# A change to a kernel

A Trainium2 kernel in Tile. Each change is traced through the code before it is run; then its result is given, and at the end why.

## The inputs

From the reference program:

~~~python
D_MODEL = 1024
BATCH = 1
SEQ = 1024
DEPTH = 1
DEC_BATCH = 8
DEC_SEQ = 8
PAST_LEN = 4096
PAGE_SIZE = 128
POOL_WINDOWS = (2, 4, 8, 16)
N_POOL_GROUPS = len(POOL_WINDOWS)
POOL_WIDTH = D_MODEL // 2
POOL_GROUP_DIM = POOL_WIDTH // N_POOL_GROUPS
POOL_STATE = max(POOL_WINDOWS) - 1
ATTN_PATTERNS = ((128, 1), (512, 4), (2048, 16))
N_ATTN_GROUPS = len(ATTN_PATTERNS)
HEAD_DIM = 64
HEADS_PER_GROUP = 4
N_HEADS = N_ATTN_GROUPS * HEADS_PER_GROUP
QKV_WIDTH = N_HEADS * HEAD_DIM
ATTN_OUT_WIDTH = HEADS_PER_GROUP * HEAD_DIM
GATE_WIDTH = D_MODEL
IN_SPLITS = (POOL_WIDTH, POOL_WIDTH + QKV_WIDTH, POOL_WIDTH + 2 * QKV_WIDTH,
             POOL_WIDTH + 3 * QKV_WIDTH, POOL_WIDTH + 3 * QKV_WIDTH + GATE_WIDTH)
IN_WIDTH = POOL_WIDTH + 3 * QKV_WIDTH + 2 * GATE_WIDTH
D_FF = 4 * D_MODEL
QBLOCK = 128
EPS = 1e-6
F32 = jnp.float32
kernel_name = 'gated_pool_dilated_attn_decoder_step'
_drawn_inputs = setup_inputs
def setup_inputs(seed: int = 0) -> dict:
    key = jax.random.key(seed)
    ks = jax.random.split(key, 20)
    nrm = lambda k, shape, sc: jax.random.normal(k, shape, F32) * sc
    return {
        'x_prompt': nrm(ks[0], (BATCH, SEQ, D_MODEL), 1.0),
        'x_sample': nrm(ks[1], (DEC_BATCH, DEC_SEQ, D_MODEL), 1.0),
        'state_pool': nrm(ks[2], (DEPTH, DEC_BATCH, POOL_STATE, POOL_WIDTH), 1.0),
        'cache_kv1': nrm(ks[3], (DEPTH, DEC_BATCH, min(ATTN_PATTERNS[0][0], PAST_LEN), 2, HEADS_PER_GROUP, HEAD_DIM), 1.0),
        'cache_kv2': nrm(ks[4], (DEPTH, DEC_BATCH, min(ATTN_PATTERNS[1][0], PAST_LEN), 2, HEADS_PER_GROUP, HEAD_DIM), 1.0),
        'cache_kv3': nrm(ks[5], (DEPTH, DEC_BATCH, min(ATTN_PATTERNS[2][0], PAST_LEN), 2, HEADS_PER_GROUP, HEAD_DIM), 1.0),
        'ln1': 1.0 + nrm(ks[6], (DEPTH, D_MODEL), 0.02),
        'w_in': nrm(ks[7], (DEPTH, D_MODEL, IN_WIDTH), D_MODEL ** -0.5),
        'q_norm': 1.0 + nrm(ks[8], (DEPTH, N_HEADS, HEAD_DIM), 0.02),
        'k_norm': 1.0 + nrm(ks[9], (DEPTH, N_HEADS, HEAD_DIM), 0.02),
        'pool_lin': nrm(ks[10], (DEPTH, N_POOL_GROUPS, POOL_GROUP_DIM, POOL_GROUP_DIM), POOL_GROUP_DIM ** -0.5),
        'pool_scale': 1.0 + nrm(ks[11], (DEPTH, POOL_WIDTH), 0.02),
        'w_pa': nrm(ks[12], (DEPTH, POOL_WIDTH, D_MODEL), POOL_WIDTH ** -0.5),
        'w_pb': nrm(ks[13], (DEPTH, ATTN_OUT_WIDTH, D_MODEL), ATTN_OUT_WIDTH ** -0.5),
        'w_o': nrm(ks[14], (DEPTH, D_MODEL, D_MODEL), D_MODEL ** -0.5),
        'ln2': 1.0 + nrm(ks[15], (DEPTH, D_MODEL), 0.02),
        'w_up': nrm(ks[16], (DEPTH, D_MODEL, D_FF), D_MODEL ** -0.5),
        'w_down': nrm(ks[17], (DEPTH, D_FF, D_MODEL), D_FF ** -0.5),
    }
def setup_inputs(seed=0):
    import zlib
    import numpy as np
    out = dict(_drawn_inputs(seed))
    spreads = {}
    factors = {'ln1': 2.726, 'q_norm': 8.0, 'k_norm': 3.852, 'pool_scale': 5.874, 'ln2': 9.881}
    for name, (base, spread) in spreads.items():
        noise = np.random.default_rng([zlib.crc32(name.encode()), seed]).standard_normal(out[name].shape)
        drawn = base * np.exp(spread * noise) if base else spread * noise
        out[name] = __import__('jax').numpy.asarray(drawn.astype(out[name].dtype))
    for name, factor in factors.items():
        out[name] = (out[name] * factor).astype(out[name].dtype)
    return out
~~~

## The kernel

This version passes the check below. Parts that the changes do not touch are left out, as marked.

~~~python
from contextlib import ExitStack
import concourse.bass as bass
import concourse.tile as tile
from concourse import mybir
from concourse._compat import with_exitstack
F32 = mybir.dt.float32
F32R = mybir.dt.float32r
AF = mybir.ActivationFunctionType
ALU = mybir.AluOpType
AX = mybir.AxisListType
PSUM = bass.MemoryType.PSUM
DRAM = bass.MemoryType.DRAM
P = 128
D = 1024
SEQ = 1024
NB, NT = 8, 8
TOK = SEQ + NB * NT
KD = D // P
CH = 384
CHUNKS = ((0, 384), (384, 384), (768, 320))
EPS = 1e-6
NEG = -1.0e30
WIN = (128, 512, 2048)
DIL = (1, 4, 16)
HD = 64
KPC = 4
# ... lines 27 to 33 stand in the diff
    v_, s_, g_, t_ = nc.vector, nc.scalar, nc.gpsimd, nc.tensor
    dma = nc.sync.dma_start
    dma_st = nc.sync.dma_start
    def pool(name, bufs=1, **kw):
        return ctx.enter_context(tc.tile_pool(name=name, bufs=bufs, **kw))
    turn = {}
    def rr(p, shape, dt, name, tag, bufs):
        n = turn[p, tag] = turn.get((p, tag), -1) + 1
        return p.tile(shape, dt, name=name, tag=f"{tag}.{n % bufs}", bufs=1)
    cp = pool("const")
# ... lines 44 to 64 left out
    actp = acts.enter_context(tc.tile_pool(name="act", bufs=1, side="right"))
    act_t = [actp.tile([P, KD, TOK], F32R, name=f"act{hl}") for hl in range(2)]
    act = [[t[:, k, :] for k in range(KD)] for t in act_t]
    act4 = [[t[:, k, :].rearrange("p (r l) -> p r l", r=4) for k in range(KD)] for t in act_t]
    R4 = TOK // 4
    def part4(c):
        return slice(CHUNKS[c][0] // 4, (CHUNKS[c][0] + CHUNKS[c][1]) // 4)
    def pieces(c):
        c0, n = CHUNKS[c]
        for q in range(4):
            a, b = max(c0, q * R4), min(c0 + n, (q + 1) * R4)
            if a < b:
                yield slice(a - c0, b - c0), slice(a, b), slice(4 * (a - q * R4) + q, 4 * (b - 1 - q * R4) + q + 1, 4)
# ... lines 78 to 85 left out
    def split(dst_hi, dst_lo, src):
        ins = s_.activation(dst_hi, src, AF.Copy)
        v_.tensor_tensor(dst_lo, src, dst_hi.bitcast(F32), op=ALU.subtract)
        return ins
    def fetch(src, name, a):
        raw = rr(wp, [P, 512], F32, name=f"raw_{name}_{a}", tag="raw", bufs=3)
        dma(raw, src[:, a:a + 512])
        return raw
    coming_up = []
    def ask_ahead():
        for p in coming_up[:3]:
            if p["raw"] is None:
                p["raw"] = fetch(p["src"], p["name"], p["a"])
    def line_up(src, name, *after):
        wt = places[:, place[0] % 3]
        place[0] += 1
        for a, key in zip(range(0, src.shape[1], 512), after):
            coming_up.append(dict(src=src, name=name, a=a, key=key, wt=wt, raw=None))
        ask_ahead()
        return wt
    def feed():
        while coming_up and coming_up[0]["key"] in ends_of:
            p = coming_up.pop(0)
            cs = slice(p["a"], p["a"] + 512)
            ins = split(p["wt"][:, 0, cs], p["wt"][:, 1, cs], p["raw"])
            behind_pe(ins, ends_of[p["key"]])
            if p["a"] + 512 == p["src"].shape[1]:
                throttle.append(ins)
            ask_ahead()
    def panel(src, name, between=None, after=None):
        n = src.shape[1]
        wt = places[:, place[0] % 3]
        place[0] += 1
        for a in range(0, n, 512):
            raw = fetch(src, name, a)
            if between is not None:
                between(a // 512)
            ins = split(wt[:, 0, a:a + 512], wt[:, 1, a:a + 512], raw)
            if after is not None:
                behind_pe(ins, after[a // 512])
        throttle.append(ins)
        return wt
    def by_k(wt, kb=KD):
# ... lines 129 to 134 left out
    def gemm(out, n_k, lhs, rhs, by_k=False, middle=None):
# ... lines 136 to 139 left out
        for j, (a, b, k) in enumerate(terms):
            last_mm[0] = t_.matmul(out, lhs(a, k), rhs(b, k), start=(j == 0), stop=(j == len(terms) - 1))
            if middle and j == len(terms) // 2 - 1:
                middle()
    dp = pool("dram", space=DRAM)
    o_d = [None] + [dp.tile([P, 4, 2, R4 - 16], F32, name=f"o_d{g}") for g in (1, 2)]
    st_d = [None] + [dp.tile([SEQ, 8], F32, name=f"st_d{g}") for g in (1, 2)]
    amix_d = dp.tile([P, 4, 4, R4], F32, name="amix_d")
    attn_d = dp.tile([P, 2, 4, R4], F32, name="attn_d")
    mix_d = [dp.tile([P, 2, 6, CH], F32, name=f"mix_d{c}") for c in range(3)]
    r_d = dp.tile([TOK], F32, name="r_d")
# ... lines 151 to 156 stand in the diff
    acc_p = accs.enter_context(tc.tile_pool(name="acc", bufs=1, space=PSUM))
    spare, held = [0], [0]
    def bank(name):
        held[0] = (held[0] + 1) % 4
        return acc_p.tile([P, 512], F32, name=name, tag=f"acc.{held[0]}", bufs=1)
    def short(name):
        spare[0] = (spare[0] + 1) % 4
        if spare[0] == 4:
            return acc_p.tile([P, 512], F32, name=name, tag="acc.3", bufs=1)
# ... lines 166 to 170 left out
    def spread(dg, r, c, out):
        n = CHUNKS[c][1]
        v_.tensor_tensor(dg, ident.unsqueeze(1).to_broadcast([P, 3, P]),
                         r[:, 3 * c:3 * c + 3].unsqueeze(2).to_broadcast([P, 3, P]), op=ALU.mult)
        t_.matmul(out[:, :n], ones, dg.rearrange("p b t -> p (b t)")[:, :n], start=True, stop=True)
    ctx.enter_context(tc.manual_schedule(engines={mybir.EngineType.PE}))
    pb, pb2, psm, psm2 = ExitStack(), ExitStack(), ExitStack(), ExitStack()
    pa, px, pam = ExitStack(), ExitStack(), ExitStack()
    xp = pa.enter_context(tc.tile_pool(name="pooling", bufs=1, side="right", reuse_waits="tile"))
    ap0 = pb.enter_context(tc.tile_pool(name="att0", bufs=1, reuse_waits="tile"))
    xq = px.enter_context(tc.tile_pool(name="xp", bufs=1, reuse_waits="tile"))
# ... lines 182 to 185 left out
    ps = px.enter_context(tc.tile_pool(name="ps_a", bufs=1, space=PSUM))
    rb_s = xp.tile([P, TOK], F32, name="rb_s")
    smp_t = ap0.tile([P, KD, 2 * NS], F32R, name="smp_t", tag="smp")
    def sample_rows():
        for s in range(2):
            for k in range(KD):
                behind_pe(v_.tensor_copy(smp_t[:, k, s * NS:(s + 1) * NS].rearrange("p (l r) -> p l r", r=4),
                                         act4[s][k][:, :, SEQ // 4:].bitcast(F32).rearrange("p r l -> p l r")))
    xs = {}
    def load_x(c, j):
        c0, n = CHUNKS[c]
        x = rr(xq, [P, 2, CH], F32, name=f"xs{c}_{j}", tag="xs", bufs=12)
        if c + j == 0:
            dma(x[:, 0, :n], i["xT"][:, 0, c0:c0 + n])
            dma(cols, i["cols"])
        else:
            dma(x[:, :, :n], i["xT"][:, 2 * j:2 * j + 2, c0:c0 + n])
        xs[c, "t", j] = x[:, :, :n]
        for k in range(2):
            xs[c, 2 * j + k] = x[:, k, :n]
    def square_x(c):
        t = [xs[c, "t", j] for j in range(4)]
        for j in (3, 0, 1, 2):
            behind_pe(s_.activation(t[j], t[j], AF.Square))
        for j in range(3):
            g_.tensor_tensor(t[3], t[3], t[j], op=ALU.add)
    def split_x(c, k):
        c0, n = CHUNKS[c]
        hi, lo = (act4[s][k][:, :, part4(c)] for s in range(2))
        x = xs[c, k].rearrange("p (l r) -> p r l", r=4)
        s_.activation(hi, x, AF.Copy, scale=ln1[:, k:k + 1])
        v_.scalar_tensor_tensor(lo, x, ln1[:, k:k + 1], hi.bitcast(F32), op0=ALU.mult, op1=ALU.subtract)
    def first(j):
        if j:
            load_x(0, j)
        else:
            dma(xs[0, 1], i["xT"][:, 1, :CH])
# ... lines 223 to 227 left out
    def pool_input(ja, wt, c, middle=None):
        c0, n = CHUNKS[c]
        pts = [acc_tile(f"a{2 * ja + m}_{c}") for m in range(2)]
        for k in range(0, KD, 2):
            for p, (a, b) in enumerate(PASSES):
                for m in range(2):
                    for kk in (k, k + 1):
                        last_mm[0] = t_.matmul(
                            pts[m][:, :n], wt[:, a, kk, m * P:(m + 1) * P], act4[b][kk][:, :, part4(c)],
                            start=(p == 0 and kk == 0), stop=(p == 2 and kk == KD - 1))
# ... lines 238 to 240 left out
    def pool_evac(ja, c, pts):
        c0, n = CHUNKS[c]
        for m in range(2):
            ext = exts[2 * ja + m]
            npr = min(n, SEQ - c0)
            s_.copy(ext[:, 15 + c0:15 + c0 + npr].rearrange("p (l r) -> p l r", r=4),
                    from4(pts[m][:, :n])[:, :npr // 4])
            if npr < n:
                new = from4(pts[m][:, :n])[:, npr // 4:].rearrange("p (t q) r -> p q r t", q=2)
                for q in range(2):
                    s_.copy(ext[:, L:].rearrange("p (b t) -> p b t", b=NB)[:, 4 * q:4 * q + 4, 15:], new[:, q])
# ... lines 252 to 255 left out
    for _ in range(12):
# ... lines 257 to 259 left out
    def x_sums(c):
        n = CHUNKS[c][1]
        rt = [rr(ps, [P, 1], F32, name=f"rt{c}_{b}", tag="rt", bufs=3) for b in range(3)]
        for b in range(3):
            w = min(P, n - b * P)
            for k in range(2):
                t_.matmul(rt[b][:w], xs[c, 6 + k][:, b * P:b * P + w], ones[:, :1], start=(k == 0), stop=(k == 1))
        for b in range(3):
            w = min(P, n - b * P)
            col = slice(3 * c + b, 3 * c + b + 1)
            v_.tensor_scalar(xms[:w, col], rt[b][:w], 1.0 / D, EPS, op0=ALU.mult, op1=ALU.add)
            g_.tensor_tensor(rtok[0][:w, col], xms[:w, col], mhalf[:w, :1], op=ALU.pow)
            v_.tensor_scalar(xeps[0][:w, col], xms[:w, col], EPS, None, op0=ALU.mult)
    def x_spread(c):
# ... lines 274 to 276 left out
        s_.copy(as4(rb_s)[:, :, part4(c)], bc[:, :n].rearrange("p (l q) -> p q l", q=4))
    def by_residue():
# ... lines 279 to 281 left out
        for g, w in ((2, 16), (1, 32)):
# ... lines 283 to 291 left out
            v_.tensor_tensor(mv, X.to_broadcast([P, 8, w]), run.unsqueeze(1).to_broadcast([P, 8, w]), op=ALU.mult)
            moves.append((g, n, mv, to))
        yield
        for g, n, mv, to in moves:
# ... lines 296 to 300 left out
            g_.tensor_tensor(rtok[g][:, :8], xg, mhalf, op=ALU.pow)
            v_.tensor_scalar(xeps[g][:, :8], xg, EPS, None, op0=ALU.mult)
    v_.memset(rtok[0], 0.0)
    for c in range(3):
# ... lines 305 to 311 left out
        if c < 2:
            for k in range(KD):
# ... lines 314 to 318 left out
    dma(cst, i["consts"])
    v_.tensor_scalar(wqs, wqc, HD ** -0.5, None, op0=ALU.mult)
    dma(states, i["stateT"].rearrange("g p b t -> p g (b t)"))
    kn = win("kn")[:, :P]
    for g in range(3):
        dma(kn[2 * g:2 * g + 2], i["qk_norm"][g, 1].rearrange("(j d) -> j d", j=2))
    open_ext(2)
    open_ext(3)
    for c in range(3):
# ... lines 328 to 331 left out
        if c == 1:
# ... lines 333 to 335 left out
            v_.tensor_tensor(wqk, wqs, wk, op=ALU.mult)
# ... lines 337 to 339 left out
    later = []
    def soon(*fs):
        if fs:
            later.append(lambda: (fs[0](), soon(*fs[1:])))
    def flush():
        while later:
            later.pop(0)()
    soon(lambda: next(moving, None), lambda: x_spread(0), lambda: x_spread(1), lambda: x_spread(2),
         lambda: dma_st(r_d.unsqueeze(0), rb_s[:1]))
    def pooling(g, res):
# ... lines 350 to 353 left out
        behind_pe(s_.copy(smp[:, :, :15], old))
        behind_pe(v_.tensor_tensor(run, run, as4(rb_s)[:, :, :SEQ // 4], op=ALU.mult))
        for q in range(2):
            new = smp[:, 4 * q:4 * q + 4, 15:]
            v_.tensor_tensor(new, new, as4(rb_s)[:, :, SEQ // 4 + q::2], op=ALU.mult)
        cur, w = ext, 1
        for st in range(g + 1):
            yield
            if st == 0:
                behind_pe(s_.copy(ends[:, g], ext[:, SEQ:SEQ + 15]))
                behind_pe(s_.copy(old, smp[:, :, 8:]))
            nxt = win(f"win{g}_{st}")
            lo = 2 * w - 1
            behind_pe(v_.tensor_tensor(nxt[:, lo:], cur[:, lo:], cur[:, lo - w:LS - w], op=ALU.add))
# ... lines 368 to 371 left out
        behind_pe(v_.tensor_tensor(fx[:, :w - 1], ssum[:, :w - 1], icnt[:, :w - 1], op=ALU.mult))
        v_.tensor_tensor(a[:, :w - 1], fx[:, :w - 1], a[:, :w - 1], op=ALU.subtract)
        v_.scalar_tensor_tensor(a[:, w - 1:], ssum[:, w - 1:], 1.0 / w, a[:, w - 1:], op0=ALU.mult, op1=ALU.subtract)
# ... lines 375 to 401 left out
    ap1 = pb.enter_context(tc.tile_pool(name="att1", bufs=1, reuse_waits="tile"))
    ap = pb.enter_context(tc.tile_pool(name="att", bufs=1, reuse_waits="tile"))
    ps = pb.enter_context(tc.tile_pool(name="ps_b", bufs=1, space=PSUM, reuse_waits="tile"))
    amp = pam.enter_context(tc.tile_pool(name="amix", bufs=1, reuse_waits="tile"))
    lin = amp.tile([P, 4, P], F32, name="lin")
    dma(lin, i["lin"])
    active, waiting, cool = [], [], [0]
# ... lines 409 to 419 left out
    def step():
# ... lines 421 to 430 left out
        if waiting and cool[0] <= 0:
            r = waiting.pop(0)
# ... lines 433 to 439 left out
        return qk, rr(ap, [P, 256], F32, name=f"v{name}", tag="v", bufs=4)
# ... lines 441 to 451 left out
        for s, copy in ((1, s_.copy), (0, v_.tensor_copy)):
# ... lines 453 to 457 left out
    def qkv_part(g, wts, blk, name, tiles, js, middle=None):
# ... lines 459 to 463 left out
        js = sorted(js, key=lambda j: wts[j])
        N = 256 * len(js)
        at = places[:, wts[js[0]]:wts[js[-1]] + 1:max(1, wts[js[-1]] - wts[js[0]])]
# ... lines 467 to 483 left out
        if js[0] < 2:
            ms = rr(ap1, [P, 8], F32, name=f"ms{name}_{js[0]}", tag="ms", bufs=4)
            r = rr(ap1, [P, 8], F32, name=f"mr{name}_{js[0]}", tag="mr", bufs=4)
            H = 4 * len(js)
# ... lines 488 to 507 left out
    def transposed(g, src, name, dst, w, n=P):
# ... lines 509 to 514 left out
    def attention(g, b, keys, qT, name):
# ... lines 516 to 520 left out
        for hp in range(2):
            for j, (kT, _) in enumerate(keys):
                for e in range(2):
                    rows = slice(e * HD, (e + 1) * HD)
# ... lines 525 to 575 left out
        v_.tensor_tensor(e, over(mm), nm, op=ALU.subtract)
        s_.activation(e, e, AF.Exp)
        v_.tensor_tensor(w, e, den, op=ALU.mult)
        v_.tensor_reduce(mm, w.rearrange("p b g h -> p b h g"), axis=AX.X, op=ALU.add)
        v_.reciprocal(mm, mm)
        v_.tensor_tensor(w, e, over(mm), op=ALU.mult)
# ... lines 582 to 587 left out
        v_.tensor_tensor(oc[0], oc[0], oc[1], op=ALU.add)
        v_.tensor_tensor(oc[0], oc[0], oc[2], op=ALU.add)
# ... lines 590 to 598 left out
        for _ in range(3 if u == 3 else 2):
# ... lines 600 to 618 left out
    kept = {}
# ... lines 620 to 627 left out
        kept[g, b] = (qkT, vt)
        yield
        start(attend_rest(g, b), (g, b))
    def attend_rest(g, b):
# ... lines 632 to 639 left out
        if g:
            if b % 2:
                behind_pe(dma_st(o_d[g][:, b // 2].rearrange("p j l -> p (j l)"), oc))
            if b == 7:
                if g == 2:
                    src, dst = sta[2].rearrange("p r c -> p (r c)"), st_d[2].rearrange("(l r) c -> l (r c)", r=8)
                else:
                    src, dst = sta[1].rearrange("p (x q) c -> p x (q c)", x=2), st_d[1].rearrange("(x l q) c -> l x (q c)", x=2, q=4)
# ... lines 648 to 656 left out
    def piece(kv, j, name):
        t = rr(sp1, [P, KPC, 256], F32, name=f"pc{name}", tag="pc", bufs=2)
        src = i["cache_kv3"]
# ... lines 660 to 664 left out
    def sample_own_keys(qs):
        g = 2
        sc = sp1.tile([P, 65, 4], F32, name="sc", tag="sc")
        js = range(0, 64, KPC)
# ... lines 669 to 685 left out
        v_.tensor_tensor(sc, sc, nm.unsqueeze(1).to_broadcast([P, 65, 4]), op=ALU.add)
# ... lines 687 to 707 left out
    def sample_shared_keys(g, qk, vt):
# ... lines 709 to 731 left out
        def prepare(n):
# ... lines 733 to 740 left out
            for h in range(4):
                rows = slice((h % 2) * HD, (h % 2 + 1) * HD)
# ... lines 743 to 847 left out
        for _ in range(8 if g else 2):
# ... lines 849 to 852 left out
        for _ in range(3):
# ... lines 854 to 873 left out
        v_.tensor_tensor(e, e, mm.unsqueeze(1).to_broadcast([P, 3, 4]), op=ALU.mult)
# ... lines 875 to 891 left out
    def sample_block(g, b, qk, vt):
        rows = o[f"kv{g + 1}_sample"][WIN[g] - NT:].rearrange("t b c -> (t b) c")
        new = new_d.rearrange("t b c -> (t b) c")
        for dst, src in ((rows[:, :256], qk[:64, 256:]), (rows[:, 256:], vt[:64])) + (
                () if g < 2 else ((new[:, :512], qk[:64]), (new[:, 512:], vt[:64]))):
            soon(lambda dst=dst, src=src: behind_pe(dma_st(dst, src)))
        if g < 2:
            start(sample_shared_keys(g, qk, vt), (g, "s"), now=True)
    def prompt_block(g, b, qk, vt):
# ... lines 901 to 908 left out
        if dst is not None:
            kw = rr(ap, [P, 256], F32, name=f"kw{g}_{b}", tag="kw", bufs=1)
            behind_pe(v_.tensor_tensor(kw, qk[:, 256:], wrow, op=ALU.mult))
            soon(lambda: (behind_pe(dma_st(dst[:, :256], kw)), behind_pe(dma_st(dst[:, 256:], vt))))
        start(attend(g, b, qk, vt), (g, "in", b), now=True)
    for g in (2, 1, 0):
        nq = i["qk_norm"]
        if g == 1:
            assert ("p", 3) in done
# ... lines 918 to 920 left out
            ap2 = pb2.enter_context(tc.tile_pool(name="att2", bufs=1, reuse_waits="tile"))
            sp1 = psm.enter_context(tc.tile_pool(name="smp1", bufs=1, side="right", reuse_waits="tile"))
            np_ = psm2.enter_context(tc.tile_pool(name="nat", bufs=1, side="right", reuse_waits="tile"))
            sp = psm2.enter_context(tc.tile_pool(name="smp2", bufs=1, side="right", reuse_waits="tile"))
# ... lines 925 to 930 left out
            v_.tensor_scalar(wT, ident.unsqueeze(1).to_broadcast([P, 2, P]), 0.0, None, op0=ALU.mult)
# ... lines 932 to 935 left out
            for hf in range(2):
                dma(qs[64 * hf:64 * hf + 64], new_d.rearrange("t b c -> (t b) c"))
            wq = sp1.tile([P, 2, 256], F32, name="wq", tag="ss")[:, 0]
            dma(wq, bass.AP(tensor=nq.tensor, offset=nq.offset + 2 * 512, ap=[[0, P], [1, 256]]))
            v_.scalar_tensor_tensor(qs[:, :256], wq, HD ** -0.5, qs[:, :256], op0=ALU.mult, op1=ALU.mult)
# ... lines 941 to 943 left out
        if g == 2:
            dma(wrow, src_w)
# ... lines 946 to 950 left out
        for blks in ((8, 0), (1,), (2,), (3,), (4,), (5,)) + (((6, 7),) if g else ((6,), (7,))):
            if g and 6 in blks:
                next_wts = [(place[0] + j) % 3 for j in range(3)]
                for j, after in enumerate((((7, 0), (6, 1), (6, 1), (7, 1)), ((7, 1), (6, 2), (6, 2), (7, 2)), ((7, 2),) * 4)):
# ... lines 955 to 958 left out
            for js in (((0, 1), (2,)) if blks[0] in (1, 2, 3, 4, 5) else ((0,), (1,), (2,))):
                for b in blks:
                    own = g < 2 and b < 8 and (g, b, js) not in ((1, 7, (1,)), (1, 6, (2,)), (1, 7, (2,)))
# ... lines 962 to 969 left out
                    wide = len(js) == 2
                    qkv_part(g, wts, b, f"{g}_{b}", tiles[b], js, middle if wide else None)
# ... lines 972 to 974 left out
                    if g < 2 and b == 8 and 0 in js:
                        dma(wrow, src_w)
                    if g == 0 and b == 8 and 2 in js:
# ... lines 978 to 982 left out
                    if 2 in js:
                        (sample_block if b == 8 else prompt_block)(g, b, *tiles[b])
                if g == 2 and 2 in js and 8 in blks:
# ... lines 986 to 988 left out
    assert {(0, "s"), (1, "s"), (0, "keys"), (1, "back")} <= done
# ... lines 990 to 993 left out
    gp = pc.enter_context(tc.tile_pool(name="gates", bufs=1, side="right", reuse_waits="tile"))
    rb_g = gp.tile([P, TOK], F32, name="rb_g")
    dma(rb_g, bass.AP(tensor=r_d.tensor, offset=r_d.offset, ap=[[0, P], [1, TOK]]))
    last = []
    units = [(c, m) for c in range(3) for m in range(2)]
    def gate(x, d, c, m, wt, bufs):
        c0, n = CHUNKS[c]
        pg = acc_tile(f"pg{x}{d}_{c}_{m}")
        gemm(pg[:, :n], KD, lambda s, k: wt[:, s, k, m * P:(m + 1) * P], lambda s, k: act[s][k][:, c0:c0 + n],
             middle=step)
        t = rr(gp, [P, CH], F32, name=f"sg{x}{d}_{c}_{m}", tag=f"sg{x}", bufs=bufs)
        v_.tensor_tensor(t[:, :n], pg[:, :n], rb_g[:, c0:c0 + n], op=ALU.mult)
        sigmoids.append(lambda: behind_pe(s_.activation(t[:, :n], t[:, :n], AF.Sigmoid)))
        if ab is not None:
            for f in [sigmoids.pop(0) for _ in range(min(2, len(sigmoids)))]:
                f()
        marks.append(last_mm[0])
# ... lines 1011 to 1015 left out
    def branches():
        nonlocal ab, abp, psc
# ... lines 1018 to 1020 left out
        abp = pc.enter_context(tc.tile_pool(name="ab", bufs=1, reuse_waits="tile"))
        psc = pc.enter_context(tc.tile_pool(name="ps_c", bufs=1, space=PSUM, reuse_waits="tile"))
        ab = abp.tile([P, 2, 6, TOK], F32R, name="ab")
        for c0, n in ((0, 512), (512, 512), (1024, 64)):
            cs = slice(c0, c0 + n)
            for ks in [slice(k, k + 1) for k in range(6)] if n == 512 else [slice(0, 4), slice(4, 6)]:
# ... lines 1027 to 1029 left out
                src = amix_d[:, ks] if ks.start < 4 else attn_d[:, ks.start - 4:ks.stop - 4]
                dma(raw, src.rearrange("p k q l -> p k (q l)")[:, :, cs])
                split(ab[:, 0, ks, cs], ab[:, 1, ks, cs], raw)
    def early(x, d, wt, n):
        ts = []
        for c, m in units[n]:
            ts.append(gate(x, d, c, m, wt, 12 if x == "a" else 3))
            if ab is None and not active and not waiting:
# ... lines 1038 to 1040 left out
    sga0 = early("a", 0, wga, slice(0, 2))
    wga1 = by_k(panel(i["w_in"][12], "ga1", after=marks[1:2] * 4))
    sga0 += early("a", 0, wga, slice(2, 5))
    wgb = by_k(panel(i["w_in"][15], "gb0", after=marks[4:5] * 4))
    sga0 += early("a", 0, wga, slice(5, 6))
    sga1 = early("a", 1, wga1, slice(0, 6))
    sgb0 = early("b", 0, wgb, slice(0, 3))
    while active or waiting:
        step()
    if ab is None:
        branches()
    while sigmoids:
        sigmoids.pop(0)()
    for d in range(4):
# ... lines 1055 to 1061 left out
        for u, (c, m) in enumerate(units):
            c0, n = CHUNKS[c]
            cs = slice(c0, c0 + n)
            ms = slice(m * P, (m + 1) * P)
# ... lines 1066 to 1073 left out
            v_.tensor_tensor(ga[:, :n], pa_[:, :n], ga[:, :n], op=ALU.mult)
            v_.tensor_tensor(gb[:, :n], pb_[:, :n], gb[:, :n], op=ALU.mult)
            v_.tensor_tensor(ga[:, :n], ga[:, :n], gb[:, :n], op=ALU.add)
            if d < 3:
                st = rr(abp, [P, 2, CH], F32R, name=f"mx{name}", tag="mx", bufs=1)
                split(st[:, 0, :n], st[:, 1, :n], ga[:, :n])
                dma_st(mix_d[c][:, :, 2 * d + m, :n], st[:, :, :n].bitcast(F32))
            else:
                last.append((c, m, ga))
                if m == 1:
                    c0 = CHUNKS[c][0]
                    for _, j, t in last:
                        split(*(act[s][6 + j][:, c0:c0 + n] for s in range(2)), t[:, :n])
                    last.clear()
                    for s in range(2):
                        g_.dma_start(act_t[s][:, :6, c0:c0 + n], mix_d[c][:, s, :, :n])
    pc.close()
    accs.close()
    psx = ctx.enter_context(tc.tile_pool(name="ps_x", bufs=1, space=PSUM, reuse_waits="tile"))
    def right(name):
        stack = ExitStack()
        return stack, stack.enter_context(tc.tile_pool(name=name, bufs=1, side="right", reuse_waits="tile"))
    def half(j):
        return slice(j * H, (j + 1) * H)
    def two(t):
        return t.rearrange("p (c n) -> p c n", c=2)
    def by_token(t, j):
        return t.rearrange("p (l q) -> p q l", q=4)[:, 2 * j:2 * j + 2, :]
    def xtile(name):
        return rr(psx, [P, 2, 512], F32, name, "x", 4)
    def xs_of(x):
        return x[:, :, :Q]
    def plane(s, a, j):
        return act_t[s][:, 4 * a:4 * a + 4, half(j)]
    y1s, y1p = right("y1")
# ... lines 1109 to 1115 stand in the diff
    v_.memset(hr, 0.0)
    rbs = {}
    def norm_sums(j):
        rt = xtile(f"rth{j}")[:, 0, :5]
        for b in range(5):
            w = min(P, H - b * P)
            t_.matmul(rt[:w, b:b + 1], sqa[j][:, b * P:b * P + w], ones[:, :1], start=True, stop=True)
        for b, w in ((slice(0, 4), P), (slice(4, 5), H % P)):
            col = slice(5 * j + b.start, 5 * j + b.stop)
            v_.tensor_scalar(hms[:w, col], rt[:w, b], 1.0 / D, EPS, op0=ALU.mult, op1=ALU.add)
            g_.tensor_tensor(hr[:w, col], hms[:w, col], mhalf[:w, b], op=ALU.pow)
    def norm_spread(j):
        dg = np_p.tile([P, 5, P], F32, name=f"dg{j}", tag="dg")
        rbs[j] = xtile(f"bc{j}")
        v_.tensor_tensor(dg, ident.unsqueeze(1).to_broadcast([P, 5, P]),
                         hr[:, 5 * j:5 * j + 5].unsqueeze(2).to_broadcast([P, 5, P]), op=ALU.mult)
        flat = dg.rearrange("p b t -> p (b t)")
        for c in range(2):
            t_.matmul(rbs[j][:, c, :Q], ones, flat[:, c * Q:(c + 1) * Q], start=True, stop=True)
    def normed(k, j):
        v_.scalar_tensor_tensor(two(y[j][k]), two(y[j][k]), ln2[:, k:k + 1], xs_of(rbs[j]), op0=ALU.mult, op1=ALU.mult)
    def first_half(k):
        split(act[0][k][:, half(0)], act[1][k][:, half(0)], y[0][k])
        dma_st(u_d[k], y[0][k])
    todo = []
    place[0] += (2 - (place[0] + 8)) % 3
    for j in range(2):
        for d in range(4):
            wt = by_k(panel(i["w_o"][d], f"o{j}{d}"))
            xr = rr(hq_p, [P, 2, TOK], F32, name=f"xr{j}{d}", tag="xr", bufs=2)
            dma(xr, i["xT"][:, 2 * d:2 * d + 2])
            for m in range(2):
                kk = 2 * d + m
                po = xtile(f"ph{kk}_{j}")
                for c in range(2):
                    cs = slice(j * H + c * Q, j * H + (c + 1) * Q)
                    gemm(po[:, c, :Q], KD, lambda s, k: wt[:, s, k, m * P:(m + 1) * P], lambda s, k: act[s][k][:, cs])
                    if todo:
                        todo.pop(0)()
                v_.tensor_tensor(two(y[j][kk]), xs_of(po), by_token(xr[:, m, :], j), op=ALU.add)
                dma_st(h_d[kk][:, half(j)], y[j][kk])
                if kk == 0:
                    s_.activation(sqa[j], y[j][kk], AF.Square)
                else:
                    sq = rr(hq_p, [P, H], F32, name=f"hq{kk}_{j}", tag="hq", bufs=2)
# ... lines 1161 to 1167 stand in the diff
    y0s.close()
    hqs.close()
# ... lines 1170 to 1176 stand in the diff
    marks_f = []
    spot = [0, 0]
    def raw_tile(name):
        return rr(wq, [P, 2 * (H + 512)], F32, name=f"raw_{name}", tag="raw", bufs=2)
    def sum_tile(name):
        return rr(wp, [P, 512], F32, name=f"sm_{name}", tag="raw", bufs=3)
    def put(t, src, shaped=False):
        view = (lambda a: a.rearrange("p (k n) -> p k n", n=P)) if shaped else (lambda a: a)
        ins = s_.activation(view(t[:, 0]), src, AF.Copy)
        v_.tensor_tensor(view(t[:, 1]), src, view(t[:, 0]).bitcast(F32), op=ALU.subtract)
        marks_f.append(ins)
        return t
    def put_up(src, shaped=False):
        spot[0] += 1
        return put(up_spots[spot[0] % 5], src, shaped)
    def put_down(w, z):
        spot[1] += 1
        at = (8704, 0, 2112, 4224, 6336)[spot[1] % 5]
        return (put(spots[:, at:at + 1024].rearrange("p (s n) -> p s n", s=2), w),
                put(spots[:, at + 1024:at + 2112].rearrange("p (s n) -> p s n", s=2), z))
    def version(hi, lo):
        return lambda s, k, c: (hi, lo)[s][:, k, c * Q:(c + 1) * Q]
    B = {"11": version(plane(0, 0, 0), plane(1, 0, 0)), "21": version(plane(0, 1, 0), plane(1, 1, 0)),
         "22": version(plane(0, 1, 1), plane(1, 1, 1))}
    by4 = lambda n: spots[:, n:n + 4 * H].rearrange("p (k n) -> p k n", k=4)
    sums_at = {1: (plane(0, 0, 1), plane(1, 0, 1)), 2: (by4(0), by4(2176)), 3: (by4(4352), by4(6528))}
# ... lines 1203 to 1236 stand in the diff
        y1s.close()
        up2s, up2 = right("up2")
    def products(x, A, Bv, first):
        for c in range(2):
            terms = [(a, b, k) for a, b in PASSES for k in range(4)]
# ... lines 1242 to 1248 stand in the diff
        load, prep, mm, post = queue[-1]
        queue[-1] = (load, prep, mm, lambda: (post(), f()))
    def run(ahead=3, load_ahead=9):
        n_load = n_prep = 0
        got = {}
        for n in range(len(queue)):
            while n_load < min(len(queue), n + load_ahead):
                if queue[n_load][0]:
                    queue[n_load][0]()
                n_load += 1
            while n_prep < min(len(queue), n + ahead):
                got[n_prep] = queue[n_prep][1]()
# ... lines 1261 to 1266 stand in the diff
    def load_panel(f):
        raws[f] = raw_tile(f"u{f}")
        for a in range(0, 2048, 512):
            dma(raws[f][:, a:a + 512], i["w_up"][f][:, a:a + 512])
    def load_first(f):
        if f % 2 == 0:
            raws["first", f // 2] = raw_tile(f"uf{f}")
        for a in range(2):
            dma(first_quarter(f, a).rearrange("p (k n) -> p k n", k=4),
                i["w_up"][f].rearrange("p (k n) -> p k n", k=8)[:, 4 * a:4 * a + 4, :P])
    def first_quarter(f, a):
# ... lines 1278 to 1286 stand in the diff
        q = {}
        def xt():
            q["x"] = xtile(f"pz{f}")
            return q["x"]
        def weights(m, a):
            return put_up(first_quarter(f, a)) if early and m == 0 else put_up(quarter(f, m, a), True)
        by_tile = lambda t: t.rearrange("p (k n) -> p k n", n=P)
        def first_post():
# ... lines 1295 to 1300 stand in the diff
            s_.activation(t, t, AF.Square)
            store_z(f, 0, t)
            firsts[f][1] = t
        def p1():
            step(lambda: weights(0, 0), lambda A: products(xt(), A, B["11"], True), first_post,
# ... lines 1306 to 1314 stand in the diff
                q["x5"] = q["x"]
# ... lines 1316 to 1322 stand in the diff
                v_.tensor_tensor(two(t), two(t), xs_of(q["x"]), op=ALU.add)
                q["u2"] = t
            step(lambda: summed(2, by_tile(sums[1]), quarter(f, 0, 0), ALU.subtract),
                 lambda A: products(xt(), A, B["T2"], True), post)
        def p7():
            def post():
# ... lines 1329 to 1335 stand in the diff
                 lambda A: products(xt(), A, B["T3"], True), post)
        def p3():
            def post():
                z12 = temp(5, f)
                v_.tensor_tensor(two(z12), two(q["u2"]), xs_of(q["x5"]), op=ALU.add)
# ... lines 1341 to 1351 stand in the diff
                 lambda A: products(q["x5"], A, B["22"], False), post)
        def p4():
            def post():
                z21 = q["u2"]
                v_.tensor_tensor(two(z21), two(z21), xs_of(q["x7"]), op=ALU.add)
# ... lines 1357 to 1363 stand in the diff
    groups = [group(f, f < FIRST) for f in range(NG)]
    for f in range(FIRST):
        groups[f][0]()
        if f == 0:
            then(lambda: norm_sums(1))
        groups[f][2]()
        if f == 0:
            then(lambda: (norm_spread(1), make_versions()))
    for f in range(NG):
# ... lines 1373 to 1427 stand in the diff
        def of(f, i_, j_):
            return i["w_down"][f][:, j_ * 1024 + i_ * 512:j_ * 1024 + i_ * 512 + 512]
        def parts(f):
            raw = q[f - f % 2]
# ... lines 1432 to 1441 stand in the diff
            if p == 4:
                dma(kept[1, f], of(f, 1, 1))
            elif p == 1:
                dma(kept[2, f], of(f, 0, 0))
            elif p != 6:
                dma(w, of(f, *((1, 0) if p in (5, 7) else (0, 1))))
            dma(z, z_d[f, :, ZI[p], :])
        def prep(f):
            w, z = parts(f)
            if p in (4, 1):
                w = kept[1 if p == 4 else 2, f]
# ... lines 1453 to 1466 stand in the diff
            if f == 0:
                q["x"] = [xtile(f"pd{p}_{t}") for t in range(4)]
            for t in range(4):
                for c in range(2):
                    for n, (a, b) in enumerate(PASSES):
                        t_.matmul(q["x"][t][:, c, :Q], A[:, a, t * P:(t + 1) * P], Z[:, b, c * Q:(c + 1) * Q],
                                  start=(f == 0 and n == 0), stop=(f == NG - 1 and n == 2))
        for f in range(NG):
            step(lambda f=f: prep(f), lambda AZ, f=f: mm(f, AZ),
# ... lines 1476 to 1480 left out
    for g, n_rows in ((2, 60), (1, 63), (0, 60)):
        src, dst = i[f"cache_kv{g + 1}"], o[f"kv{g + 1}_sample"]
        for w in range(0, WIN[g] - NT, n_rows):
            cut = lambda t, a: t[a:a + n_rows].rearrange("w b c -> w (b c)").rearrange("w (x c) -> (w x) c", x=2)
            shifts.append((cut(dst, w), cut(src, w + NT)))
    late = throttle[13:] + marks_f[:-20]
    for n, (d, a) in enumerate(shifts):
        ins = g_.dma_start(d, a)
        tc.add_manual_dep(ins.ins, late[n * len(late) // len(shifts)].ins.name,
                          mybir.DependencyInfo(mybir.DependencyClass.Sync, mybir.DependencyReason.DATA), reason="pace")
def _constants(np):
    q, k = np.arange(128)[:, None], np.arange(128)[None, :]
    z = lambda ok: np.where(ok, 0.0, NEG)
    parts = [
# ... lines 1495 to 1502 left out
    for r in (1, 4):
        new = j - 128
        ok = np.where(j < 128, j * r + t % r >= t, (new <= t) & ((t - new) % r == 0))
        parts.append(z(ok))
    parts += [
# ... lines 1508 to 1510 left out
    return np.ascontiguousarray(np.concatenate(parts, axis=1).astype(np.float32))
_OUTS = {
    "yT": (1024, 1088), "pool_prompt": (4, 128, 15), "pool_sample": (4, 128, 8, 15),
# ... lines 1514 to 1542 left out
def _outputs(np, r):
    c = np.ascontiguousarray
    y = r["yT"].T
# ... lines 1546 to 1574 left out
~~~

## The check

Each version is built for the chip and then run in the instruction-level simulator with its race detector on. The run must end, and the outputs must be finite and agree with the reference within bounds. A version can fail by a data race, a semaphore race, a deadlock, NaN or inf, wrong values, a read of memory that it has not written, or a refusal by the build. The simulator fills memory that was never written with NaN and refuses most reads of bytes that still belong to an earlier tile. Tile gives a tile its slot at its first write; tiles of one tag take their slots in the order in which the code first writes them, while other ready work may be reordered; a deadlock over slots is found when the kernel is built.

## Change 1, to the kernel above

~~~diff
--- before.py
+++ after.py
@@ -27,7 +27,7 @@
 H = TOK // 2
 Q = TOK // 4
 NG = 16
-FIRST = 3
+FIRST = 5
 @with_exitstack
 def decoder_step(ctx, tc, i, o):
     nc = tc.nc
@@ -151,6 +151,7 @@
     h_d = dp.tile([KD, P, TOK], F32, name="h_d")
     u_d = dp.tile([KD, P, H], F32, name="u_d")
     z_d = dp.tile([NG, P, 7, H], F32, name="z_d")
+    p_d = dp.tile([FIRST, P, H], F32, name="p_d")
     new_d = dp.tile([NT, NB, 768], F32, name="new_d")
     so_d = [dp.tile([NT, NB, 4, 66], F32, name=f"so_d{g}") for g in range(2)]
     accs = ExitStack()
@@ -1109,7 +1110,8 @@
     nps, np_p = right("hn")
     hqs, hq_p = right("hq")
     y0s, y0p = right("y0")
-    y = [[pool_.tile([P, H], F32, name=f"y{j}_{k}") for k in range(KD)] for j, pool_ in enumerate((y0p, y1p))]
+    fours = [[pool_.tile([P, 4, H], F32, name=f"y{j}_{a}") for a in range(2)] for j, pool_ in enumerate((y0p, y1p))]
+    y = [[fours[j][k // 4][:, k % 4] for k in range(KD)] for j in range(2)]
     sqa = [np_p.tile([P, H], F32, name=f"sqa{j}") for j in range(2)]
     hms = np_p.tile([P, 10], F32, name="hms")
     hr = np_p.tile([P, 10], F32, name="hr")
@@ -1161,7 +1163,8 @@
                     s_.activation(sq, y[j][kk], AF.Square)
                     v_.tensor_tensor(sqa[j], sqa[j], sq, op=ALU.add)
         if j == 0:
-            todo += [lambda: norm_sums(0), lambda: norm_spread(0)]
+            wait = lambda: None
+            todo += [wait, wait, lambda: norm_sums(0), wait, lambda: norm_spread(0)]
             todo.append(lambda: [normed(k, 0) for k in range(KD)])
             todo += [lambda k=k: first_half(k) for k in range(KD)]
     assert not todo
@@ -1170,7 +1173,7 @@
     wq = pool("wq", reuse_waits="tile")
     ups = ExitStack()
     up = ups.enter_context(tc.tile_pool(name="up", bufs=1, reuse_waits="tile"))
-    up2s = up2 = op = None
+    up2s = up2 = op = parked = running = None
     spots = places.rearrange("p a s n -> p (a s n)")
     apart = [up.tile([P, 2, 512], F32R, name=f"apart{n}") for n in range(2)]
     up_spots = [spots[:, 8704 + 1024 * n:9728 + 1024 * n].rearrange("p (s n) -> p s n", s=2) for n in range(3)] + apart
@@ -1203,34 +1206,35 @@
     def make_versions():
         nonlocal up2s, up2
         nps.close()
-        fours = ups.enter_context(tc.tile_pool(name="t4", bufs=1, reuse_waits="tile"))
-        sums_at[4] = tuple(fours.tile([P, 4, H], F32R, name=f"t4_{s}") for s in range(2))
+        fours_t = ups.enter_context(tc.tile_pool(name="t4", bufs=1, reuse_waits="tile"))
+        sums_at[4] = tuple(fours_t.tile([P, 4, H], F32R, name=f"t4_{s}") for s in range(2))
         res, rep = right("again")
-        u12, u22 = y[1][:4], y[1][4:]
-        def again(k):
-            t = rr(rep, [P, H], F32, name=f"re{k}", tag="re", bufs=4)
-            dma(t, u_d[k])
-            return t
-        def parts(n, k, f):
-            hi, lo = (t[:, k, :] for t in sums_at[n])
-            split(hi, lo, f)
-        u11 = [again(k) for k in range(4)]
+        u12, u22 = fours[1]
+        u11 = rep.tile([P, 4, H], F32, name="u11")
+        pairs = (slice(0, 2), slice(2, 4))
+        def minus(out, a, b):
+            for k in pairs:
+                v_.tensor_tensor(out[:, k], a[:, k], b[:, k], op=ALU.subtract)
+        def parts(hi, lo, f):
+            for k in pairs:
+                split(hi[:, k], lo[:, k], f[:, k])
+        for k in range(4):
+            dma(u11[:, k], u_d[k])
         for k in range(4):
             normed(k, 1)
-            v_.tensor_tensor(u11[k], u12[k], u11[k], op=ALU.subtract)
-            parts(1, k, u11[k])
+        minus(u11, u12, u11)
+        parts(*sums_at[1], u11)
+        for k in range(4, 8):
+            normed(k, 1)
+        minus(u11, u22, u11)
+        parts(*sums_at[2], u11)
+        minus(u12, u22, u12)
+        parts(*sums_at[3], u12)
+        parts(plane(0, 1, 1), plane(1, 1, 1), u22)
         for k in range(4):
-            normed(4 + k, 1)
-            split(act[0][4 + k][:, half(1)], act[1][4 + k][:, half(1)], u22[k])
-            g_.tensor_tensor(u12[k], u22[k], u12[k], op=ALU.subtract)
-            v_.tensor_tensor(u22[k], u22[k], u11[k], op=ALU.subtract)
-            parts(2, k, u22[k])
-        u21 = [again(4 + k) for k in range(4)]
-        for k in range(4):
-            parts(3, k, u12[k])
-        for k in range(4):
-            g_.tensor_tensor(u21[k], u21[k], u22[k], op=ALU.subtract)
-            parts(4, k, u21[k])
+            dma(u12[:, k], u_d[4 + k])
+        minus(u12, u12, u11)
+        parts(*sums_at[4], u12)
         for n in range(1, 5):
             B[f"T{n}"] = version(*sums_at[n])
         res.close()
@@ -1242,7 +1246,7 @@
             for n, (a, b, k) in enumerate(terms):
                 t_.matmul(x[:, c, :Q], A[:, a, k * P:(k + 1) * P], Bv(b, k, c),
                           start=(first and n == 0), stop=(n == len(terms) - 1), skip_group_check=not first)
-    queue = []
+    queue, later = [], []
     def step(prep, mm, post, load=None):
         queue.append((load, prep, mm, post))
     def then(f):
@@ -1261,6 +1265,8 @@
                 n_prep += 1
             queue[n][2](got.pop(n))
             queue[n][3]()
+            if later:
+                later.pop(0)()
     raws, sums, firsts = {}, {}, {}
     def quarter(f, m, a):
         return raws[f][:, :2048].rearrange("p (k n) -> p k n", k=8)[:, 4 * a:4 * a + 4, m * P:(m + 1) * P]
@@ -1278,9 +1284,10 @@
         n = (f % 2 * 2 + a) * 512
         return raws["first", f // 2][:, n:n + 512]
     def temp(n, name):
-        return rr(up if n < 3 else up2, [P, H], F32, name=f"t{n}_{name}", tag=f"t{n}", bufs=FIRST if n < 3 else 1)
+        return rr(up if n < 3 else up2, [P, H], F32, name=f"t{n}_{name}", tag=f"t{n}", bufs=3 if n < 3 else 1)
     def relu_squared(t):
-        v_.scalar_tensor_tensor(t, t, 0.0, t, op0=ALU.max, op1=ALU.mult)
+        s_.activation(t, t, AF.Relu)
+        s_.activation(t, t, AF.Square)
     def store_z(f, n, t):
         dma_st(z_d[f, :, n, :], t)
     def group(f, early):
@@ -1295,6 +1302,8 @@
             t = temp(1, f)
             firsts[f] = [t, None, q["x"]]
             s_.copy(two(t), xs_of(q["x"]))
+            if early:
+                dma_st(p_d[f], t)
         def second_post():
             t = temp(2, f)
             s_.activation(two(t), xs_of(firsts[f][2]), AF.Relu)
@@ -1306,9 +1315,14 @@
                  (lambda: load_first(f)) if early else (lambda: load_panel(f)))
         def p2():
             step(lambda: weights(0, 1), lambda A: products(firsts[f][2], A, B["21"], False), second_post)
+        def back():
+            load_panel(f)
+            for n, src in ((1, p_d[f]), (2, z_d[f, :, 0, :])):
+                firsts[f][n - 1] = temp(n, f"again{f}")
+                dma(firsts[f][n - 1], src)
         def summed(n, a, b, op):
             sums[n] = sum_tile(f"{n}_{f}")
-            g_.tensor_tensor(by_tile(sums[n]), a, b, op=op)
+            v_.tensor_tensor(by_tile(sums[n]), a, b, op=op)
             return put_up(sums[n])
         def p5():
             def post():
@@ -1316,7 +1330,7 @@
                 q["s5"] = temp(4, f)
                 s_.copy(two(q["s5"]), xs_of(q["x"]))
             step(lambda: summed(1, quarter(f, 1, 0), quarter(f, 1, 1), ALU.add),
-                 lambda A: products(xt(), A, B["T1"], True), post, (lambda: load_panel(f)) if early else None)
+                 lambda A: products(xt(), A, B["T1"], True), post, back if early else None)
         def p6():
             def post():
                 t = firsts[f][0]
@@ -1329,7 +1343,7 @@
                 q["x7"] = q["x"]
                 u3 = temp(3, f)
                 v_.tensor_tensor(two(u3), two(q["u2"]), xs_of(q["x"]), op=ALU.add)
-                g_.tensor_tensor(q["s5"], u3, q["s5"], op=ALU.add)
+                v_.tensor_tensor(q["s5"], u3, q["s5"], op=ALU.add)
                 relu_squared(q["s5"])
                 store_z(f, 2, q["s5"])
             step(lambda: summed(3, quarter(f, 0, 0), quarter(f, 1, 0), ALU.subtract),
@@ -1341,11 +1355,11 @@
                 relu_squared(z12)
                 t1, t2 = temp(3, f"t1_{f}"), temp(6, f)
                 z11, z22 = firsts[f][1], q["s5"]
-                g_.tensor_tensor(t1, z12, z11, op=ALU.subtract)
+                v_.tensor_tensor(t1, z12, z11, op=ALU.subtract)
                 store_z(f, 3, t1)
                 v_.tensor_tensor(t2, z22, t1, op=ALU.subtract)
                 store_z(f, 4, t2)
-                g_.tensor_tensor(z12, z22, z12, op=ALU.subtract)
+                v_.tensor_tensor(z12, z22, z12, op=ALU.subtract)
                 store_z(f, 5, z12)
                 q["t2"] = t2
             step(lambda: summed(4, quarter(f, 0, 1), by_tile(sums[2]), ALU.subtract),
@@ -1357,7 +1371,7 @@
                 relu_squared(z21)
                 store_z(f, 1, z21)
                 t4 = temp(7, f)
-                g_.tensor_tensor(t4, z21, q["t2"], op=ALU.subtract)
+                v_.tensor_tensor(t4, z21, q["t2"], op=ALU.subtract)
                 store_z(f, 6, t4)
             step(lambda: weights(1, 1), lambda A: products(q["x7"], A, B["T4"], False), post)
         return p1, p5, p2, p6, p7, p3, p4
@@ -1373,55 +1387,54 @@
         for n, p in enumerate(groups[f]):
             if f >= FIRST or n not in (0, 2):
                 p()
-    kept, acs, vws, hs, rows = {}, {}, {}, {}, {}
+    kept, hs, rows = {}, {}, {}
     def turn_over():
-        nonlocal op
+        nonlocal op, parked, running
         ups.close()
         up2s.close()
         acts.close()
         op = ctx.enter_context(tc.tile_pool(name="down", bufs=1, side="right", reuse_waits="tile"))
+        parked, running = (op.tile([P, 4, H], F32, name=n) for n in ("parked", "running"))
         for n in (1, 2):
             for f in range(NG):
                 kept[n, f] = op.tile([P, 512], F32, name=f"kept{n}_{f}")
     then(turn_over)
-    def out_row(t, kt, tag):
-        rows[kt] = op.tile([P, TOK], F32, name=f"row{kt}", tag=f"{tag}.{t}")
-    def finish_row(kt, x, js):
-        for j in js:
-            if x is None:
-                s_.copy(by_token(rows[kt], j), two(hs[kt][:, half(j)]))
-            else:
-                v_.tensor_tensor(by_token(rows[kt], j), two(hs[kt][:, half(j)]), xs_of(x), op=ALU.add)
+    def adds(kt, j, src):
+        return lambda: v_.tensor_tensor(hs[kt][:, half(j)], hs[kt][:, half(j)], src, op=ALU.add)
+    def row_half(kt, j, src):
+        v_.tensor_tensor(by_token(rows[kt], j), two(hs[kt][:, half(j)]), src, op=ALU.add)
+    def new_row(kt):
+        rows[kt] = op.tile([P, TOK], F32, name=f"row{kt}", tag=f"row.{kt % 4}")
+    def row_done(kt):
+        dma_st(o["yT"][kt * P:(kt + 1) * P], rows[kt])
     def post_down(p, xs):
+        assert not later
         for t in range(4):
             x = xs_of(xs[t])
-            if p == 2:
-                acs[t] = op.tile([P, 2, H], F32, name=f"ac{t}", tag=f"ac.{t}")
-                vws[t] = op.tile([P, 2, H], F32, name=f"vw{t}", tag=f"vw.{t}")
-                s_.copy(two(acs[t][:, 0]), x)
-            if p == 4:
-                s_.copy(two(acs[t][:, 1]), x)
+            v, w = parked[:, t], running[:, t]
+            if p in (2, 4):
+                kt = t if p == 2 else 4 + t
+                v_.tensor_tensor(two(hs[kt][:, half(0)]), two(hs[kt][:, half(0)]), x, op=ALU.add)
             if p == 1:
-                s_.copy(two(vws[t][:, 1]), x)
-                v_.tensor_tensor(two(acs[t][:, 0]), two(acs[t][:, 0]), x, op=ALU.add)
+                s_.copy(two(w), x)
+                later.append(adds(t, 0, w))
             if p == 5:
-                s_.copy(two(vws[t][:, 0]), x)
+                s_.copy(two(v), x)
+                later.extend((adds(t, 1, v), adds(4 + t, 1, v)))
             if p == 6:
-                a, c, v, w = acs[t][:, 0], acs[t][:, 1], vws[t][:, 0], vws[t][:, 1]
                 v_.tensor_tensor(two(w), two(w), x, op=ALU.add)
-                g_.tensor_tensor(v, v, w, op=ALU.add)
-                g_.tensor_tensor(c, c, w, op=ALU.add)
-                for kt, j, s in ((t, 0, a), (t, 1, v), (4 + t, 0, c), (4 + t, 1, v)):
-                    (g_ if j else v_).tensor_tensor(hs[kt][:, half(j)], hs[kt][:, half(j)], s, op=ALU.add)
-                out_row(t, 4 + t, "ac")
-                out_row(t, t, "vw")
-                finish_row(t, None, (0,))
+                later.extend((adds(4 + t, 0, w), adds(t, 1, w), adds(4 + t, 1, w)))
             if p == 7:
-                finish_row(4 + t, xs[t], (0, 1))
-                dma_st(o["yT"][(4 + t) * P:(5 + t) * P], rows[4 + t])
+                s_.copy(two(v), x)
+                new_row(4 + t)
+                later.append(lambda t=t, v=v: row_half(4 + t, 0, two(v)))
+                later.append(lambda t=t, v=v: (row_half(4 + t, 1, two(v)), row_done(4 + t)))
             if p == 3:
-                finish_row(t, xs[t], (1,))
-                dma_st(o["yT"][t * P:(t + 1) * P], rows[t])
+                row_half(t, 1, x)
+                row_done(t)
+        if p == 7:
+            for t in range(4):
+                later.append(lambda t=t: (new_row(t), s_.copy(by_token(rows[t], 0), two(hs[t][:, half(0)]))))
     ZI = {2: 1, 4: 6, 1: 0, 5: 3, 6: 4, 7: 5, 3: 2}
     def down_stage(p):
         q = {}
@@ -1432,10 +1445,10 @@
             at = f % 2 * (H + 512)
             return raw[:, at:at + 512], raw[:, at + 512:at + 512 + H]
         def load(f):
-            if f == 0 and p == 5:
-                for kt in range(KD):
-                    hs[kt] = op.tile([P, TOK], F32, name=f"hs{kt}")
-                    dma(hs[kt], h_d[kt])
+            if p == 2 and f >= KD:
+                kt = f - KD
+                hs[kt] = op.tile([P, TOK], F32, name=f"hs{kt}")
+                dma(hs[kt], h_d[kt])
             if f % 2 == 0:
                 q[f] = raw_tile(f"d{p}_{f}")
             w, z = parts(f)
@@ -1453,14 +1466,14 @@
             elif p in (5, 6):
                 k1 = kept[1, f]
                 if p == 5:
-                    g_.tensor_tensor(k1, w, k1, op=ALU.add)
+                    v_.tensor_tensor(k1, w, k1, op=ALU.add)
                 else:
-                    g_.tensor_tensor(k1, k1, kept[2, f], op=ALU.subtract)
+                    v_.tensor_tensor(k1, k1, kept[2, f], op=ALU.subtract)
                 w = k1
             elif p == 7:
-                g_.tensor_tensor(w, kept[2, f], w, op=ALU.subtract)
+                v_.tensor_tensor(w, kept[2, f], w, op=ALU.subtract)
             elif p == 3:
-                g_.tensor_tensor(w, w, kept[1, f], op=ALU.subtract)
+                v_.tensor_tensor(w, w, kept[1, f], op=ALU.subtract)
             return put_down(w, z)
         def mm(f, AZ):
             A, Z = AZ
~~~

### Trace

1. Hunks in order:
   - `FIRST` goes from 3 to 5.
   - DRAM tile `p_d` is added.
   - `y` becomes slices of four `[P, 4, H]` tiles.
   - `todo` gains `wait` entries.
   - `parked` and `running` are declared.
   - `make_versions` is rewritten over `u11`, `u12` and `u22`, with two-plane operations.
   - A list `later` is popped once per step in `run`.
   - `temp` for n < 3 keeps 3 slots, no longer tied to `FIRST`. `relu_squared` becomes two activations.
   - The early `first_post` also stores to `p_d[f]`.
   - A new `back` reloads both temps and serves as the load of the early groups' p5.
   - Several gpsimd operations move to vector.
   - The down phase swaps `ac`/`vw` for `parked`/`running`, four `row` tags and deferred adds. `hs` loads move to p == 2, f >= 8.

2. `todo`: five entries, one `normed` entry and eight `first_half` entries make 14. During j = 1 there are 4·2·2 = 16 pops, so `assert not todo` holds. `norm_sums(0)` runs at pop 3, `norm_spread(0)` at pop 5 and `normed` at pop 6, so `rbs[0]` is set before it is read.

3. `make_versions`: is any plane read before it is written?
   - `dma(u11[:, k], u_d[k])` fills all four planes, from `u_d` stored by `first_half`.
   - `normed(k, 1)` for 0..3 precedes `minus(u11, u12, u11)`, and for 4..7 precedes `minus(u11, u22, u11)`.
   - With old u11, u12, u22, u21, the sums are u12−u11, then u22−u12+u11, then u22−u12, then u21−(u22−u12+u11).
   - The removed code formed the same four. `u12` is refilled only after `parts(*sums_at[3], u12)`. This closes.

4. Space in `down`: the old `ac` and `vw` were 8 tags of 2·H·4 = 4352 bytes, 34816 in all. The new `parked` and `running` are 2·4·2176 = 17408 and the four row tags are 4·4352 = 17408, again 34816. `u11` is 8704 bytes, as were the four `re` slots of 2176.

5. Queue indices. Each early group appends p1 and p2, so indices 0 to 9 are p1(0), p2(0), p1(1), p2(1), ..., p1(4), p2(4). `then` replaces `queue[-1]` and adds none. The second loop skips n = 0 and 2, so group 0 gives p5 = 10, p6 = 11, p7 = 12, p3 = 13, p4 = 14. Then p5(1) = 15, and group 5 begins at 35.

6. When does `back(0)` run? It is the load of index 10. In `run`, `while n_load < min(len(queue), n + load_ahead)` with the default 9 issues index 10 at n = 2, before that trip's `mm` and post. The call of `run` is left out, but the new `hs` loads agree with 9. `turn_over` is in the post of the last up step L. The first down stage's f = 8 has index L + 9 and is loaded at n = L + 1, just after `op` exists.

7. Are the reloaded bytes written? `dma_st(p_d[f], t)` for f = 0 comes at n = 0 and `store_z(f, 0, t)` at n = 1, both before n = 2. For f = 1 the reload is at n = 7 and the stores at n = 2 and 3. No read of unwritten DRAM.

8. Slots of `t1`, by `rr` with 3 tags of one buffer each:
   - n = 0: `first_post(0)`, slot 0.
   - n = 2, load part: `temp(1, "again0")`, slot 1.
   - n = 2, post: `first_post(1)`, slot 2.
   - n = 4: `first_post(2)`, slot 0. The tile there was read by its own store and is free.
   - n = 6: `first_post(3)`, slot 1, which is the slot of `again0`.

9. How long does `again0` live? `firsts[0][0]` is that tile. p6(0), index 11, takes `t = firsts[f][0]`, adds its PSUM and sets `q["u2"] = t`. p7(0) reads `q["u2"]`, p3(0) reads it, and p4(0), index 14, uses it as `z21`, with `store_z(f, 1, z21)` and the `t4` subtraction. Its release therefore waits for work of index 14.

10. Can `first_post(3)` be late without harm? Its `s_.copy(two(t), xs_of(q["x"]))` is the first write of the slot-1 tile, so it must wait for step 14's accessors. The same copy reads the PSUM of `pz3`. Index 7, p2(3), runs `products(firsts[f][2], A, B["21"], False)` into that same PSUM tile, continuing the sum. The matmul must come after the copy, since it overwrites what the copy reads.

11. Could the TensorE work of index 14 go ahead of index 7? `tc.manual_schedule(engines={mybir.EngineType.PE})` is entered on `ctx`, so PE instructions keep program order. The Trainium skill's TensorE page also says matmuls start and complete in program order. The cycle: copy of `first_post(3)` → release of `again0` → post of p6(0) to p4(0) → matmuls 11 to 14 → matmul 7 → that copy. The copy cannot go ahead of `again0`, because tiles of one tag are first written in code order and `again0` is written at n = 2.

12. `t2` repeats it: `second_post(0)` slot 0 at n = 1, `again0` slot 1 at n = 2, `second_post(1)` slot 2 at n = 3, `second_post(2)` slot 0 at n = 5, `second_post(3)` slot 1 at n = 7. The `again0` tile there is `firsts[0][1]`, read as `z11` in p3(0) at n = 13. The PSUM tile of group 3 is also held meanwhile.

13. Would a smaller look-ahead dissolve it? `back(0)` would have to come after `first_post(4)` at n = 8, which needs a look-ahead of 2 or less. The printed default is 9, and the old code had no reload among these temps.

14. Down phase: p == 1 defers 4 adds, p == 5 defers 8, p == 6 defers 12, and p == 7 defers 8 + 4 = 12. Each stage has 16 steps, so `assert not later` holds. Contributions: rows 0..3 half 0 get x2 + x1, half 1 gets x5 + x1 + x6 + x3. Rows 4..7 half 0 get x4 + x1 + x6 + x7, half 1 gets x5 + x1 + x6 + x7. The removed code gave the same sums.

15. Engine moves: gpsimd operations become vector ones on SBUF operands. Each PSUM-reading vector operation has one PSUM input, legal by the Trainium skill's PSUM page. Nothing here fails before the cycle.

16. Weighing: arithmetic, space and reload ordering hold. The slot cycle of steps 8 to 11 exists on every schedule, given the default look-ahead, and slot deadlocks are found while the kernel is built. The forecast is a deadlock over tag `t1.1`, between `again0` and the temp of early group 3.

Verdict before the run: it deadlocks (chance of passing: 6 in 100).

### Result

The version deadlocked.

~~~text
DeadlockException: Deadlock detected!
Tile t2_again1_9071 (needed by I-9072, InstDMACopy from kernel.py::1322) is waiting for a slot of tag 't2.1' of pool 'up' (bufs=1); all of that tag's slots are held by t2_again0_8912.
Tile t1_3_9061 (needed by I-9062, InstTensorCopy from kernel.py::1304) is waiting for a slot of tag 't1.1' of pool 'up' (bufs=1); all of that tag's slots are held by t1_again0_8910.
Tile raw_u2_9228 (needed by I-9229, InstDMACopy from kernel.py::1276) is waiting for a slot of tag 'raw.1' of pool 'wq' (bufs=1); all of that tag's slots are held by raw_u0_8905.
Tile raw_u3_9406 (needed by I-9407, InstDMACopy from kernel.py::1276) is waiting for a slot of tag 'raw.0' of pool 'wq' (bufs=1); all of that tag's slots are held by raw_u1_9064.
Tile sm_3_1_9345 (needed by I-9346, InstTensorTensor from kernel.py::1325) is waiting for a slot of tag 'raw.2' of pool 'w' (bufs=1); all of that tag's slots are held by sm_4_0_9198.
Tile sm_2_1_9310 (needed by I-9311, InstTensorTensor from kernel.py::1325) is waiting for a slot of tag 'raw.1' of pool 'w' (bufs=1); all of that tag's slots are held by sm_3_0_9167.
If the tiles on a line above must be live at the same time, raise bufs= for their tag or give some of them another tag.
  line 1584, in kernel: with _tile.TileContext(nc, schedule_with_timeline_sim=True) as tc:
~~~

## Trying a fix

Steps 8 to 11 found it: `t1_3` waits for `t1.1`, held by `t1_again0`. For `t2`, step 12 missed that `back(1)` runs before the post at n = 7, so `t2_again1`, not group 3's temp, meets `t2_again0`. Early temps need slots no reload holds.

~~~diff
--- before.py
+++ after.py
@@ -1284,6 +1284,7 @@
         n = (f % 2 * 2 + a) * 512
         return raws["first", f // 2][:, n:n + 512]
-    def temp(n, name):
-        return rr(up if n < 3 else up2, [P, H], F32, name=f"t{n}_{name}", tag=f"t{n}", bufs=3 if n < 3 else 1)
+    def temp(n, name, brief=False):
+        return rr(up if n < 3 else up2, [P, H], F32, name=f"t{n}_{name}", tag=f"t{n}b" if brief else f"t{n}",
+                  bufs=2 if n < 3 and not brief else 1)
     def relu_squared(t):
         s_.activation(t, t, AF.Relu)
@@ -1300,5 +1301,5 @@
         by_tile = lambda t: t.rearrange("p (k n) -> p k n", n=P)
         def first_post():
-            t = temp(1, f)
+            t = temp(1, f, early)
             firsts[f] = [t, None, q["x"]]
             s_.copy(two(t), xs_of(q["x"]))
@@ -1306,5 +1307,5 @@
                 dma_st(p_d[f], t)
         def second_post():
-            t = temp(2, f)
+            t = temp(2, f, early)
             s_.activation(two(t), xs_of(firsts[f][2]), AF.Relu)
             s_.activation(t, t, AF.Square)
~~~

Early temps wait only for the preceding early temp's store. Reloads alternate between two slots: `again2` waits for group 0's last post at 14 and is read from 21 on. One plus two slots keep the total at three per kind, so space is unchanged. Later groups use the same two slots in turn, which suffices. The main risk is a fault in the rewritten `make_versions` or down phase that the build never reached. Chance of passing: 77 in 100.

The patched version passed the check.

The run confirms the split of tags: it builds and passes, and was not run on a chip. The patch cures the fault and keeps the prefetch. It gives up the three-slot rotation: early temps have one slot, reloads and later groups two. The forecast's "waits for group 0's last post at 14" is true of `t1` only; in `t2`, `again0` is last read at 13. The risk named in `make_versions` and the down phase did not appear.

## Why change 1 failed

The rule, from the task's statement of Tile, is that a slot is taken at first write, in code order within a tag. With manually ordered PE work, a temp that an earlier queue step needs must not come next in a slot after a reload that only a later step frees.

Before the change `FIRST` was 3 and three slots held the three early temps of each kind. The early groups' `p5` loaded only a panel, so no reload entered the rotation.

On a chip. The build stops while the instructions are being ordered, so no program exists and nothing reaches a chip.

The trace in hindsight. The forecast was right, and steps 8 to 11 decided it. Step 12 is false in "`second_post(3)` slot 1 at n = 7", as the first try says; that temp would take `t2.2`. Its opening, "`t2` repeats it", is false with it: `t2_again1` is first read in group 1's `p3` at index 18, and `again0` is last read at 13, so that wait alone closes no cycle. Step 13 is false in "needs a look-ahead of 2 or less": with 3, `again0` would take `t1.1` in trip 8, after `first_post(3)` took slot 0, and `first_post(4)` would take slot 2 (not run). Step 6 rested on the left-out call of `run`; the failing result fits the default of 9. The patched version passes with the reload still in the load part, so the look-ahead did not have to shrink.

To carry over. When a prefetched reload is added to a rotating tag that earlier queue steps still draw from, number the first writes in issue order, look-ahead included. Check that no earlier step, on which an in-order engine queue waits, lands on the slot of a tile released only by later steps.
